# A change to a kernel

A Trainium2 kernel in Tile. Each change is traced through the code before it is run; then its result is given, and at the end why.

## The inputs

From the reference program:

~~~python
D_MODEL = 1024
BATCH = 1
SEQ = 512
DEPTH = 2
DEC_BATCH = 8
DEC_SEQ = 4
PAST_LEN = 4096
PAGE_SIZE = 128
N_MIXERS = 2
N_CONV_LAYERS = (DEPTH + 1) // 2
N_RET_LAYERS = DEPTH // 2
CONV_WIDTH = 3
N_HEADS = 4
QK_DIM = D_MODEL
HEAD_DK = QK_DIM // N_HEADS
V_DIM = 2 * D_MODEL
HEAD_DV = V_DIM // N_HEADS
RET_IN = 2 * QK_DIM + 2 * V_DIM
CHUNK = 128
D_FF = -(-8 * D_MODEL // (3 * 256)) * 256
RMS_EPS = 1e-6
GN_EPS = 1e-6
ROPE_BASE = 10000.0
kernel_name = "hybrid_shortconv_retention_decode_step"
_drawn_inputs = setup_inputs
def setup_inputs(seed: int = 0) -> dict:
    key = jax.random.key(seed)
    ks = jax.random.split(key, 16)
    nrm = jax.random.normal
    D = D_MODEL
    return {
        "x_prompt": nrm(ks[0], (BATCH, SEQ, D), jnp.float32),
        "x_sample": nrm(ks[1], (DEC_BATCH, DEC_SEQ, D), jnp.float32),
        "state_conv": nrm(ks[2], (N_CONV_LAYERS, DEC_BATCH, CONV_WIDTH - 1, D), jnp.float32),
        "state_ret": 0.5 * nrm(ks[3], (N_RET_LAYERS, DEC_BATCH, N_HEADS, HEAD_DK, HEAD_DV), jnp.float32),
        "norm_mix": 1.0 + 0.02 * nrm(ks[4], (DEPTH, D), jnp.float32),
        "norm_ffn": 1.0 + 0.02 * nrm(ks[5], (DEPTH, D), jnp.float32),
        "conv_w_in": nrm(ks[6], (N_CONV_LAYERS, D, 3 * D), jnp.float32) * D ** -0.5,
        "conv_w": nrm(ks[7], (N_CONV_LAYERS, CONV_WIDTH, D), jnp.float32) * CONV_WIDTH ** -0.5,
        "conv_w_out": nrm(ks[8], (N_CONV_LAYERS, D, D), jnp.float32) * D ** -0.5,
        "ret_w_in": nrm(ks[9], (N_RET_LAYERS, D, RET_IN), jnp.float32) * D ** -0.5,
        "ret_gn": 1.0 + 0.02 * nrm(ks[10], (N_RET_LAYERS, V_DIM), jnp.float32),
        "ret_w_out": nrm(ks[11], (N_RET_LAYERS, V_DIM, D), jnp.float32) * V_DIM ** -0.5,
        "ffn_w_gate": nrm(ks[12], (DEPTH, D, D_FF), jnp.float32) * D ** -0.5,
        "ffn_w_up": nrm(ks[13], (DEPTH, D, D_FF), jnp.float32) * D ** -0.5,
        "ffn_w_down": nrm(ks[14], (DEPTH, D_FF, D), jnp.float32) * D_FF ** -0.5,
        "final_norm": 1.0 + 0.02 * nrm(ks[15], (D,), jnp.float32),
    }
def setup_inputs(seed=0):
    import zlib
    import numpy as np
    out = dict(_drawn_inputs(seed))
    spreads = {}
    factors = {'norm_ffn': 3.157, 'ret_gn': 7.439, 'final_norm': 2.848}
    for name, (base, spread) in spreads.items():
        noise = np.random.default_rng([zlib.crc32(name.encode()), seed]).standard_normal(out[name].shape)
        drawn = base * np.exp(spread * noise) if base else spread * noise
        out[name] = __import__('jax').numpy.asarray(drawn.astype(out[name].dtype))
    for name, factor in factors.items():
        out[name] = (out[name] * factor).astype(out[name].dtype)
    return out
~~~

## The kernel

This version passes the check below. Parts that the changes do not touch are left out, as marked.

~~~python
from contextlib import ExitStack
import concourse.bass as bass
import concourse.tile as tile
from concourse import mybir
from concourse._compat import with_exitstack
F32 = mybir.dt.float32
F32R = mybir.dt.float32r
AF = mybir.ActivationFunctionType
ALU = mybir.AluOpType
P = 128
D = 1024
KT = D // P
SEQ = 512
NB = 8
DS = 4
NS = NB * DS
T = SEQ + NS
HT = T // 2
NH = 4
DV = 512
# ... lines 21 to 27 left out
NCONST = 512 + 32 + 2 * P + 4 * P + 2
NVEC = 80
NSLOT = NB * (2 + DS)
TS = NSLOT + SEQ
# ... lines 32 to 41 left out
def hybrid_decode_kernel(ctx: ExitStack, tc: tile.TileContext, a: dict, o: dict):
    nc = tc.nc
    const = ctx.enter_context(tc.tile_pool(name="const", bufs=1))
# ... lines 45 to 64 left out
    def each(fn, pt, *aps):
        if isinstance(pt, list):
            for hf in range(2):
                fn(pt[hf][:, :HT], *[ap[:, hf, :] for ap in aps])
        else:
            fn(pt[:, :, :HT], *aps)
    cb = const.tile([P, NCONST], F32, tag="cb", name="cb")
    mask_p = cb[:, 0:512]
    mask_s = cb[:, 512:544]
    ident = cb[:, 544 : 544 + P]
    mean_w = cb[:, 672 : 672 + P]
    mask_r = cb[:, 1312:1314]
# ... lines 77 to 96 left out
    R = resid.tile([P, 2, HT], F32, tag="R", name="R")
# ... lines 98 to 126 left out
    def project(pt, wh, wl, off, ah, al, first=True, last=True, ks=None, hfs=(0, 1), weave=iter(())):
        ks = list(ks or range(len(ah)))
        for k in ks:
            c = slice(off + k * P, off + (k + 1) * P)
            for i, (w, act) in enumerate(((wh, ah), (wh, al), (wl, ah))):
                for hf in hfs:
                    last_product[0] = nc.tensor.matmul(
                        half(pt, hf)[:, :HT],
                        w[:, c],
                        act[k][:, hf * HT : (hf + 1) * HT],
# ... lines 137 to 176 left out
    def rms_scale(sample=False, pt=None, rest=4):
# ... lines 178 to 195 left out
        for tt, hf, at, lo, hi in (
            (0, 0, 0, 0, P), (1, 0, P, 0, P), (2, 0, 2 * P, 0, HT - 2 * P),
            (2, 1, 0, HT - 2 * P, P), (3, 1, 3 * P - HT, 0, P), (4, 1, SEQ - HT, P - NS, P),
# ... lines 199 to 252 left out
        return {
            1: part(p1, 0), 2: part(p1, 1), 6: part(p2, 0), 5: part(p2, 1),
            7: part(p3, 0), 4: part(p3, 1), 3: part(p4, 0),
        }
    OPERAND = {1: 0, 5: 1, 2: 2, 3: 3, 7: 4, 6: 5, 4: 6}
    class Job:
        def __init__(self, srcs, operand, sw, take, sums=False):
            self.srcs, self.operand, self.sw, self.take, self.sums = srcs, operand, sw, take, sums
        order = (6, 5, 2)
        weave = iter(())
        def prepare(self, adding=False):
            self.w = weights7(*self.srcs, self.sw, adding, self.sums)
        def product(self, out, which, first):
            wh, wl = self.w[which]
            for k in range(KP):
                c = slice(k * P, (k + 1) * P)
                bh, bl = self.operand(k, which)
                for i, (w, b) in enumerate(((wh, bh), (wh, bl), (wl, bh))):
                    last = nc.tensor.matmul(
                        out, w[:, c], b,
                        start=(first and k == 0 and i == 0), stop=(k == KP - 1 and i == 2),
                        skip_group_check=True,
                    )
                if which not in (5, 6, 2):
                    with tc.issue_after(last.ins):
                        next(self.weave, None)
        def begin(self):
            self.a = bank()[:, :HT]
            self.product(self.a, 1, True)
            self.take("u1", self.a)
        def middle(self):
            for which in self.order:
                if which == 6:
                    self.product(self.a, 6, False)
                    self.take("u2", self.a)
                elif which == 5:
                    self.c = bank()[:, :HT]
                    self.product(self.c, 5, True)
                else:
                    self.b = bank()[:, :HT]
                    self.product(self.b, 2, True)
                    self.take("c11", self.b)
            self.product(self.a, 7, False)
            self.take("u3", self.a)
            self.take("c22", self.c)
        def end(self):
            self.product(self.a, 4, False)
            self.take("c21", self.a)
            self.product(self.c, 3, False)
            self.take("c12", self.c)
    def run(jobs, order, after, steps):
        jobs[0].order = order
        jobs[0].begin()
        jobs[0].weave = jobs[1].weave = steps
        for i, job in enumerate(jobs):
            nxt = jobs[i + 1] if i + 1 < len(jobs) else None
            if nxt is not None:
                nxt.prepare()
            job.middle()
            if nxt is not None:
                nxt.begin()
            job.end()
            after(i)
    last_snapshot = [None]
    def summed(dst, finish):
        def take(what, src):
            d = dst()
            at = {"1": d[:, 0, :HT], "2": d[:, 0, HT:], "3": d[:, 1, HT:]}
            if what[0] == "u":
                last_snapshot[0] = nc.scalar.activation(at[what[1]], src, AF.Copy)
            elif what != "c21":
                d = at[{"c11": "1", "c12": "2", "c22": "3"}[what]]
                nc.vector.tensor_add(d, d, src)
            finish(what, src)
        return take
    wide("mmss")
    with ExitStack() as c0:
        low = c0.enter_context(tc.tile_pool(name="cv0", bufs=1, reuse_waits="tile"))
        sw = c0.enter_context(tc.tile_pool(name="cvs", bufs=1, reuse_waits="tile"))
        tp = c0.enter_context(tc.tile_pool(name="cv", bufs=4, reuse_waits="tile"))
# ... lines 333 to 338 stand in the diff
            parts = [slice(0, P), slice(P, KP * P), slice(KP * P, KT * P)]
            nc.sync.dma_start(x[0], a["xT"][0])
            nc.scalar.dma_start(vec, a["vec"])
            pieces[0][2](parts[0])
            pieces[1][2](parts[0], nc.scalar)
            queued = last_load[0]
            pieces[2][2](parts[0])
            with tc.issue_after(queued.ins):
                nc.scalar.activation(R[:, 0, 0:1], ones[:, 0:1], AF.Silu)
            wm = bank()
            for _ in range(WARM):
                nc.tensor.matmul(wm[:, :P], ones, ones, start=True, stop=True)
            steps = [lambda c=slice(hf * HT, (hf + 1) * HT): split_x(0, g_mix(0, 0), c) for hf in range(2)]
            steps[1:1] = [lambda: pieces[0][3](parts[0])]
            steps += [lambda p=p: p[3](parts[0]) for p in pieces[1:]]
            for kt in range(1, KT):
                steps.append(lambda kt=kt: split_x(kt, g_mix(0, kt)))
                nc.sync.dma_start(x[kt], a["xT"][kt])
                if kt in (1, 3):
                    for p in pieces:
                        p[2](parts[1 + kt // 3])
                        steps.append(lambda p=p, kt=kt: p[3](parts[1 + kt // 3]))
            last = steps[0]()
# ... lines 362 to 368 stand in the diff
            pts = [psum() for _ in range(3)]
            for kt in range(KT):
                for p, pt in zip(pieces, pts):
                    project(pt, p[0], p[1], 0, xh, xl, kt == 0, kt == KT - 1, ks=[kt])
            return pts
        def products(f, js, weave=iter(())):
            pts = []
            for j in js:
                wh, wl = load_piece(a["cvin"][3 * f + j], KT * P)
                pt = psum()
                project(pt, wh, wl, 0, xh, xl, weave=weave)
                pts.append(pt)
            return pts
        sums = {}
        def operand_sums(k):
            f = fs[k]
            for j in range(2):
                kt = k + j * KP
                nc.scalar.activation(f[:, 2 * j : 2 * j + 2, :], halves(x[kt]), AF.Copy, scale=g_mix(0, kt))
            b11, b12, b21, b22 = [f[:, j, :] for j in range(4)]
            nc.vector.tensor_sub(b11, b12, b11)
            nc.vector.tensor_sub(b12, b22, b12)
            nc.vector.tensor_sub(b22, b22, b11)
            nc.vector.tensor_sub(b21, b21, b22)
            sums[k] = [one.tile([P, 4, HT], F32R, tag=f"{t}{k}", name=nm(t)) for t in ("oh", "ol")]
            split(*sums[k], f)
        def operand(k, which):
            if which in (1, 2, 3):
                kt, c = k + (KP if which > 1 else 0), slice(HT, T) if which == 3 else slice(0, HT)
                return xh[kt][:, c], xl[kt][:, c]
            return [t[:, {5: 0, 7: 1, 4: 2, 6: 3}[which], :] for t in sums[k]]
        def temp(tag, n=T):
            return tp.tile([P, 2 * TS], F32, tag="t", name=nm(tag))[:, : 2 * n].rearrange("p (a b) -> p a b", a=2)
        def slots(t):
            return t[..., :NSLOT].rearrange("p a (b s) -> p a b s", s=6)
        def tokens(t):
            return t[:, :, SEQ:].rearrange("p a (b s) -> p a b s", s=DS)
# ... lines 406 to 415 stand in the diff
                for j in (1, 2):
                    nc.vector.scalar_tensor_tensor(
                        y[:, i, :], u[:, i, j : j + TS], w_cv(j, f + i), y[:, i, :], op0=ALU.mult, op1=ALU.add
                    )
            if scaled:
                r = R.rearrange("p a b -> p (a b)").unsqueeze(1).to_broadcast([P, 2, T])
                nc.vector.tensor_mul(y[:, :, NSLOT:], y[:, :, NSLOT:], r[:, :, :SEQ])
                nc.vector.tensor_mul(slots(y)[..., :DS], slots(y)[..., :DS], tokens(r))
            return y
        def mixed_in(b, y, f):
            nc.vector.tensor_mul(b[:, :, :SEQ], b[:, :, :SEQ], y[:, :, NSLOT:])
            nc.vector.tensor_mul(tokens(b), tokens(b), slots(y)[..., :DS])
            yhh = low.tile([P, 2, T], F32R, tag=f"y{f // 2}", name=nm("yh"))
            split(yhh, yll[:, f : f + 2, :], b)
            yh.extend(yhh[:, i, :] for i in range(2))
        yh = []
        yll = high.tile([P, KT, T], F32R, tag="yl", name="yl")
# ... lines 433 to 441 stand in the diff
        with ExitStack() as order:
            for last in (last_x[0], last_x[1], last_square[0]):
                order.enter_context(tc.issue_after(last.ins))
            for k in range(KP):
                operand_sums(k)
        nc.vector.tensor_mul(R2, R, R)
        for d, r, j in ((c, R2, 1), (b, R, 0)):
            nc.vector.tensor_mul(halves(d[:, 0, :]), halves(d[:, 0, :]), r)
            each(lambda p, di, ri: nc.vector.tensor_mul(di, p, ri), pts[1][j], halves(d[:, 1, :]), r)
        for i in range(2):
            ph = pts[i][2]
            nc.vector.tensor_mul(u[:, i, NSLOT + 2 : NSLOT + 2 + HT], half(ph, 0)[:, :HT], c[:, i, :HT])
            nc.vector.tensor_mul(u[:, i, NSLOT + 2 + HT :], half(ph, 1)[:, : SEQ - HT], c[:, i, HT:SEQ])
            nc.vector.tensor_mul(
                slots(u)[:, i, :, 2:], half(ph, 1)[:, SEQ - HT : HT].rearrange("p (b s) -> p b s", s=DS),
                tokens(c)[:, i],
            )
        c2, pair = temp("c"), {}
        for i in range(2):
            (pt,) = products(2 + i, [1])
            each(lambda p, di, ri: nc.vector.tensor_mul(di, p, ri), pt, halves(c2[:, i, :]), R2)
        def job(f, j):
            def take(what, src):
                if what == "c21":
                    nc.scalar.activation(pair[j][:, 1, :HT], src, AF.Copy)
                elif what == "c12" and j == 1:
                    r = sqlast.unsqueeze(1).to_broadcast([P, 2, T])
                    nc.vector.tensor_mul(pair[1], pair[1], r)
                elif what == "c12" and j == 2:
                    u = signal()
                    edges(u, f)
                    nc.vector.tensor_mul(u[:, :, NSLOT + 2 :], pair[1][:, :, :SEQ], pair[2][:, :, :SEQ])
                    nc.vector.tensor_mul(slots(u)[..., 2:], tokens(pair[1]), tokens(pair[2]))
                    pair["y"] = taps(u, f)
                elif what == "c12":
                    mixed_in(pair[0], pair["y"], f)
            def dst(fresh=[True]):
                if fresh[0]:
                    fresh[0] = False
                    pair[j] = temp("bch"[j])
                return pair[j]
            return Job([a["cvin"][3 * (f + i) + j] for i in range(2)], operand, sw, summed(dst, take), True)
        pair[1] = c2
        jobs = [job(f, j) for f in range(2, KT, 2) for j in (1, 2, 0) if f > 2 or j != 1]
        jobs[0].prepare()
# ... lines 487 to 492 stand in the diff
            project(early[-1][2], *early[-1][:2], 0, yh, yl, last=False, ks=range(KT - 2))
        for i, n in enumerate(PAIRED[0]):
            if i < 2:
                wh, wl, pt = early[i]
                project(pt, wh, wl, 0, yh, yl, first=False, ks=(KT - 2, KT - 1))
            else:
                wh, wl = load_piece(a["cvout"][n], KT * P)
                pt = psum()
                project(pt, wh, wl, 0, yh, yl)
            residual(n, pt)
    def ffn(layer, next_gain, then=None):
        with ExitStack() as c1:
            tp = c1.enter_context(tc.tile_pool(name=f"ff{layer}", bufs=4, reuse_waits="tile"))
            sw = c1.enter_context(tc.tile_pool(name=f"sw{layer}", bufs=1, reuse_waits="tile"))
            fp = c1.enter_context(tc.tile_pool(name=f"ffp{layer}", bufs=2, reuse_waits="tile"))
            one = c1.enter_context(tc.tile_pool(name=f"ffo{layer}", bufs=1, reuse_waits="tile"))
            lp = c1.enter_context(tc.tile_pool(name=f"ffl{layer}", bufs=1, reuse_waits="tile"))
            def operand_tiles(i, blocks):
                pool = lp if i == KP - 1 else one
                return [pool.tile([P, blocks, HT], F32R, tag=f"{t}{i}", name=nm(t)) for t in ("oh", "ol")]
            oh, ol = zip(*[operand_tiles(i, 7) for i in range(KP)])
            def hidden(m):
                if m == HJ - 1:
                    return [[t[0][:, 2 * i : 2 * i + 2, :].rearrange("p a b -> p (a b)") for i in range(2)] for t in (oh, ol)]
                s = m % KP
                return (xh[s], xh[s + KP]), (xl[s], xl[s + KP])
            def tail(m, g, u):
                hs, ls = hidden(m)
                for i in range(2):
                    split(hs[i], ls[i], u[:, i, :])
            blocks = {}
            def operand(kt):
                k = kt % KP
                if kt < KP:
                    blocks[k] = fp.tile([P, 5, HT], F32, tag="f", name=nm("f"))
                f = blocks[k]
                where = f[:, 0:5:4, :] if kt < KP else f[:, 2:4, :]
                nc.scalar.activation(where, halves(x[kt]), AF.Copy, scale=g_ffn(layer, kt))
                return (operands_left if kt < KP else operands_rest)(f, oh[k], ol[k])
            def gate_up(m):
                made = {}
                def tile2(tag):
                    if tag not in made:
                        made[tag] = tp.tile([P, 2, T], F32, tag="gu", name=nm(tag))
                    return made[tag]
                def gate(what, src):
                    g = tile2("g")
                    r = R.rearrange("p a b -> p (a b)").unsqueeze(1).to_broadcast([P, 2, T])
                    if what == "c21":
                        nc.scalar.activation(g[:, 1, :HT], src, AF.Copy)
                    elif what == "c12":
                        nc.vector.tensor_mul(g, g, r)
                        nc.scalar.activation(g, g, AF.Silu)
                        nc.vector.tensor_mul(g, g, r)
                def up(what, src):
                    g, u = tile2("g"), tile2("u")
                    if what == "c21":
                        nc.vector.tensor_mul(u[:, 1, :HT], src, g[:, 1, :HT])
                    elif what == "c22":
                        nc.vector.tensor_mul(u[:, 1, HT:], u[:, 1, HT:], g[:, 1, HT:])
                    elif what == "c12":
                        nc.vector.tensor_mul(u[:, 0, :], u[:, 0, :], g[:, 0, :])
                        tail(m, g, u)
                return [
                    Job(
                        [a["ffgu"][layer, 2 * j + q] for j in (m, m + HJ)],
                        lambda k, which: [t[k][:, OPERAND[which], :] for t in (oh, ol)], sw,
                        summed(lambda tag="gu"[q]: tile2(tag), (gate, up)[q]),
                    )
                    for q in range(2)
                ]
            def group_acts(ms):
                hl = [hidden(m) for m in ms]
                return [h[i] for i in range(2) for h, _ in hl], [l[i] for i in range(2) for _, l in hl]
            def group_weights(n, ms, spare=False):
                c = slice(ms[0] * P, (ms[-1] + 1) * P)
                w = wts.tile([P, 2, len(ms) * P], F32, tag="w", name=nm("w"))
                for i in range(2):
                    last_load[0] = nc.sync.dma_start(w[:, i, :], a["ffdn"][layer, i * KT + n][:, c])
                wh, wl = parts2(2 * len(ms) * P, *((fp, ("f", "f")) if spare else ()))
# ... lines 573 to 620 left out
            last = groups[-1]
            late = LATE if layer == 1 else 0
            wide("mms" if late else "smm")
            down(last, made_in[: KT - late])
            if layer == 1:
                final(last, group_acts(last), group_weights, fp, tp)
            if then is not None:
                then(tp, fp, sw, operand_tiles)
    def final(ms, acts, group_weights, fp, tp):
        ah, al = acts
        ws = [group_weights(n, ms) for n in range(KT - LATE, KT)]
        sums = {}
        def products(hf):
            c = slice(hf * HT, (hf + 1) * HT)
            for n in range(KT - LATE, KT):
                wh, wl = ws[n - KT + LATE]
                pt = [None, None]
                pt[hf] = bank()
                project(pt, wh, wl, 0, ah, al, hfs=(hf,))
                nc.vector.tensor_add(x[n][:, c], x[n][:, c], half(pt, hf)[:, :HT])
                square_sum(n, tp, "gu", 4, c=c, add=nc.vector)
                yield
        def gained(hf):
            c = slice(hf * HT, (hf + 1) * HT)
            y = [fp.tile([P, 4, HT], F32, tag="f", name=nm("ya")), tp.tile([P, 4, HT], F32, tag="gu", name=nm("yb"))]
            for kt in range(KT):
                with tc.issue_after(last_square[0].ins) if hf and kt == KT - 2 else ExitStack():
                    nc.scalar.activation(y[kt // 4][:, kt % 4, :], x[kt][:, c], AF.Copy, scale=g_fin(kt))
            return y
        def scale(hf):
            pt = bank()
            mq = pt[:, 496:499]
            for i, at in enumerate((0, P, HT - P)):
                cols = slice(hf * HT + at, hf * HT + at + P)
                last_sum[hf] = nc.tensor.matmul(mq[:, i : i + 1], sqacc[:, cols], mean_w[:, 0:1], start=True, stop=True)
            nc.vector.tensor_scalar_add(rN[:, :3], mq, EPS)
            nc.gpsimd.tensor_tensor(rN[:, :3], rN[:, :3], expo[:, :3], op=ALU.pow)
            yield
            for i, (lo, hi) in enumerate(((0, P), (0, P), (3 * P - HT, P))):
                last_spread[0] = spread(pt[:, i * P : i * P + hi - lo], i, lo, hi)
            sums[hf] = pt[:, :HT]
        def out(hf, y, w):
            yy = y[w // 2][:, w % 2 * 2 : w % 2 * 2 + 2, :]
            if w == 0:
                with tc.issue_after(last_square[0].ins):
                    nc.scalar.activation(R[:, hf, :], sums[hf], AF.Copy)
                for i in range(2):
                    nc.gpsimd.tensor_tensor(yy[:, i, :], yy[:, i, :], R[:, hf, :], op=ALU.mult)
            else:
                nc.vector.tensor_mul(yy, yy, sums[hf].unsqueeze(1).to_broadcast([P, 2, HT]))
            q = nc.sync if w % 2 else nc.scalar
            q.dma_start(o["yT"][hf][:, 2 * w : 2 * w + 2], yy)
        last_sum, last_spread = {}, [None]
        def idle(n, ins):
            with tc.issue_after(ins):
                wm = bank()
                for _ in range(n):
                    last_spread[0] = nc.tensor.matmul(wm[:, :P], ones, ones, start=True, stop=True)
        drain(products(0))
        first, second = scale(0), products(1)
        next(second)
        next(first)
        y0 = gained(0)
        drain(second)
        drain(first)
        out(0, y0, 0)
        out(0, y0, 1)
        idle(4, last_spread[0].ins)
        rest = scale(1)
        with tc.issue_after(last_spread[0].ins):
            next(rest)
        idle(5, last_sum[1].ins)
        y1 = gained(1)
        out(0, y0, 2)
        out(0, y0, 3)
        drain(rest)
        for w in range(4):
            out(1, y1, w)
    dram = ctx.enter_context(tc.tile_pool(name="dram", bufs=1, space=bass.MemoryType.DRAM))
    qk_made = [dram.tile([P, 2, T], F32, tag=f"qk{w}", name=nm("qkm")) for w in range(2)]
# ... lines 701 to 706 stand in the diff
        for part in (MADE[:KP], MADE[KP:]):
            for (wh, wl), pt in zip(ws, pts):
                first = part[0] == MADE[0]
                project(pt, wh, wl, 0, xh, xl, first, not first, ks=part, weave=iter(()) if first else steps)
        qs = []
        for dt in range(2):
            qw = load_piece(a["rtqk"][0, dt], KT * P, adding=True)
            qs.append(psum() if dt else [bank(), bank()])
            project(qs[dt], *qw, 0, xh, xl, weave=steps)
        drain(steps)
        made = [tp.tile([P, 2, T], F32, tag="gu", name=nm("qk")) for _ in range(2)]
        for which, two in ((1, pts), (0, qs)):
            for dt, pt in enumerate(two):
                each(lambda p, d: nc.scalar.activation(d, p, AF.Copy), pt, halves(made[which][:, dt, :]))
            nc.scalar.dma_start(qk_made[which], made[which])
        sums = {}
        for i, k in enumerate(MADE[::2]):
            f = fp.tile([P, 4, HT], F32, tag="f", name=nm("f"))
            with ExitStack() as order:
                for last in last_x:
                    order.enter_context(tc.issue_after(last.ins))
                for j in range(2):
                    kt = k + j * KP
                    nc.scalar.activation(f[:, 2 * j : 2 * j + 2, :], halves(x[kt]), AF.Copy, scale=g_mix(1, kt))
                b11, b12, b21, b22 = [f[:, j, :] for j in range(4)]
                nc.vector.tensor_sub(b11, b12, b11)
            nc.vector.tensor_sub(b12, b22, b12)
            nc.vector.tensor_sub(b22, b22, b11)
            nc.vector.tensor_sub(b21, b21, b22)
            sums[k] = operand_tiles((i + 1) % KP, 4)
            split(*sums[k], f)
        def operand(k, which):
            if which in (1, 2, 3):
                kt, c = k + (KP if which > 1 else 0), slice(HT, T) if which == 3 else slice(0, HT)
                return xh[kt][:, c], xl[kt][:, c]
            return [t[:, {5: 0, 7: 1, 4: 2, 6: 3}[which], :] for t in sums[k]]
        def gates(h, n):
            made = {}
            def tile2():
                if not made:
                    made[0] = tp.tile([P, 2, T], F32, tag="gu", name=nm("gate"))
                return made[0]
            def gate(what, src):
                g = tile2()
                if what == "c21":
                    nc.scalar.activation(g[:, 1, :HT], src, AF.Copy)
                elif what == "c12":
                    r = R.rearrange("p a b -> p (a b)").unsqueeze(1).to_broadcast([P, 2, T])
                    nc.vector.tensor_mul(g, g, r)
                    nc.scalar.activation(g, g, AF.Silu)
                    for i in range(2):
                        nc.scalar.activation(g[:, i, :], g[:, i, :], AF.Copy, scale=g_ret(h * 4 + n + i))
                    nc.scalar.dma_start(gate_made[h][:, n : n + 2, :], g)
            return Job([a["rtg"][h, n + i] for i in range(2)], operand, sw, summed(tile2, gate))
        jobs = [gates(h, n) for h in AHEAD for n in (0, 2)]
        jobs[0].prepare()
        run(jobs, (2, 5, 6), lambda i: None, iter(()))
    ffn(0, lambda kt: g_mix(1, kt), ahead)
    with ExitStack() as c2:
        wide("m")
        vp = c2.enter_context(tc.tile_pool(name="rtv", bufs=1, reuse_waits="tile"))
        qp = c2.enter_context(tc.tile_pool(name="rtq", bufs=1, reuse_waits="tile"))
        kp = c2.enter_context(tc.tile_pool(name="rtk", bufs=1, reuse_waits="tile"))
        tp = c2.enter_context(tc.tile_pool(name="rt", bufs=2, reuse_waits="tile"))
        one = c2.enter_context(tc.tile_pool(name="rt1", bufs=1, reuse_waits="tile"))
        sp = c2.enter_context(tc.tile_pool(name="st", bufs=3, reuse_waits="tile"))
        qm = one.tile([P, 2, 4, 2, 8], F32, tag="qm", name="qm")
        scp = one.tile([P, P], F32R, tag="scp", name="scp")
        nc.gpsimd.memset(scp.bitcast(F32), 0.0)
        nc.gpsimd.memset(qm, 0.0)
        places = one.tile([NS, 4, P], F32R, tag="places", name="places")
        with tc.issue_after(last_residual[0].ins):
            nc.vector.tensor_copy(places, cb[:NS, 800 : 800 + 4 * P].rearrange("p (w c) -> p w c", w=4))
        sum4 = one.tile([P, NS], F32R, tag="sum4", name="sum4")
        part4 = one.tile([P, 2, NS], F32, tag="part4", name="part4")
        for i in range(2):
            nc.vector.tensor_add(
                part4[:, i, :], ident[:, 2 * i * NS : (2 * i + 1) * NS], ident[:, (2 * i + 1) * NS : (2 * i + 2) * NS]
            )
        nc.vector.tensor_add(sum4, part4[:, 0, :], part4[:, 1, :])
# ... lines 787 to 809 left out
        def qk_loaded(st):
# ... lines 811 to 813 left out
            for which in (1, 0):
# ... lines 815 to 817 left out
                if which:
                    for hf in range(2):
                        c = slice(hf * HT, (hf + 1) * HT)
                        t = kp.tile([P, 2, HT], F32, tag="rt0", name=nm("rt0"), bufs=1)
# ... lines 822 to 827 left out
        def qk_project(h, st, which, dt, inside=None):
# ... lines 829 to 861 left out
        def value(h, st):
# ... lines 863 to 865 left out
            for c in range(4):
                wh, wl = load_piece(a["rtv"][h, c], 2 * DV, keep=raw)
                for k2 in range(2):
                    kt = 2 * c + k2
                    cw = slice(k2 * DV, (k2 + 1) * DV)
# ... lines 871 to 875 left out
                if c % 2:
                    with tc.issue_after(last.ins):
                        for g in range(4):
                            kt = 2 * c - 2 + g
                            nc.tensor.matmul(
                                pvs[g * NS : (g + 1) * NS, 0, :], xs[:, kt, :],
                                raw[kt // 2][:, kt % 2 * DV : (kt % 2 + 1) * DV],
# ... lines 883 to 897 left out
            v4 = tp.tile([P, 2, DV], F32R, tag="mid", name=nm("v4"), bufs=1)
# ... lines 899 to 904 left out
            v2 = [pool.tile([NS, DV], F32R, tag=f"rt{i}", name=nm("v2"), bufs=1) for i, pool in enumerate((kp, tp))]
            split(*v2, pvs[:NS, 1, :])
            vh = vp.tile([P, 4, DV], F32R, tag="vyh", name=nm("vh"), bufs=1)
            vl = swapped(h == 1, [P, 4, DV], F32R, "vl")
# ... lines 909 to 933 left out
        def state(h, st, c):
            knh, knl, k2 = st["kn"]
            vh, vl, v2 = st["v"]
            if c == 0:
                st["state"] = [bank(), bank()]
                st["mid"] = [
                    tp.tile([P, 2, DV], F32R, tag=t, name=nm("mid"), bufs=1) for t in ("rot0", "mid")
# ... lines 941 to 948 left out
            for dt, pt in enumerate(st["state"]):
                if c == 0:
                    split(st["mid"][0][:, dt, :], st["mid"][1][:, dt, :], pt)
                else:
                    so = tp.tile([P, DV], F32, tag="yn", name=nm("so"), bufs=2)
                    nc.scalar.activation(so, pt, AF.Copy)
                    nc.sync.dma_start(o["retp"][h, dt], so)
        def sample_operands(h, st):
# ... lines 957 to 960 left out
            vs = qp.tile([P, DV], F32R, tag="vs", name=nm("vs"), bufs=1)
# ... lines 962 to 968 left out
        def gate_project(h, st, n):
            if n == 0:
                st["gate"] = []
            if h == NH - 1 and n % 2 == 0:
# ... lines 973 to 984 left out
        def scores(h, st, c):
# ... lines 986 to 990 left out
            cs = slice(c * 256, (c + 1) * 256)
            for i in range(2):
                js = token_tiles(2 * c + i)
                for dt in range(2):
                    mm3(
                        pt[:, i * 256 : (i + 1) * 256], kh[:, dt, js], kl[:, dt, js],
                        qh[:, dt, cs], ql[:, dt, cs], dt == 0, dt == 1,
                    )
            sf = kp.tile([P, 384], F32, tag="rt0", name=nm("sf"), bufs=1)
            nc.vector.tensor_mul(sf[:, :256], pt[:, :256], mask_p[:, :256])
            nc.vector.tensor_mul(sf[:, 256:], pt[:, 384:], mask_p[:, :P])
            split(st["sh"][:, c, :], st["sl"][:, c, :], sf)
        def normalized(src, tag="yn"):
# ... lines 1004 to 1009 left out
            yn = tp.tile([P, DV], F32, tag=tag, name=nm("yn"), bufs=2 if tag == "yn" else 1)
# ... lines 1011 to 1027 left out
        def gated(h, st, yn, it, pt=None):
# ... lines 1029 to 1058 left out
        rets_in = a["rets"].rearrange("(g r) h d p v -> r h d p g v", r=2)
        rets_out = o["rets"].rearrange("(g r) h d p v -> r h d p g v", r=2)
        def states_load(h, st, i):
            r, dt = RD[i]
            S = st["S"][i] = sp.tile([P, 4, DV], F32, tag="S", name=nm("S"))
# ... lines 1064 to 1130 left out
        st = qk_start(0)
        qk_loaded(st)
        older = None
        for h in range(NH):
            more = h + 1 < NH
# ... lines 1136 to 1192 left out
                held_project(h, 2, single=True)
            yn3 = normalized(p3)
            if not more:
                held_project(h, 3)
            gated_pair(h, st, (yns, 4), (yn3, 3))
            if more:
                qk_project(h + 1, nxt, 0, 0)
                qk_project(h + 1, nxt, 0, 1)
            if not more:
                held_project(h, 0, False, single=True)
                held_project(h, 1, False)
                last_project(h, st)
            older, st = st, nxt
    ffn(1, None)
def _tables(np):
    half = P
    inv = np.power(np.float32(10000.0), -np.arange(half, dtype=np.float32) / np.float32(half)).astype(np.float32)
    pos = np.concatenate([np.arange(SEQ), np.tile(PAST + np.arange(DS), NB)]).astype(np.float32)
    ang = (inv[:, None] * pos[None, :]).astype(np.float32).astype(np.float64)
    rope = np.stack([np.cos(ang), np.sin(ang)]).astype(np.float32)
    tp, ts = np.arange(SEQ), np.tile(np.arange(DS), NB)
    gtab = np.zeros((NH, 2, T))
    for h in range(NH):
        g = _gamma(h)
        gtab[h, 0] = np.concatenate([g ** (tp - (SEQ - 1.0)), g ** (ts - (DS - 1.0))])
        gtab[h, 1] = np.concatenate([g ** (SEQ - 1.0 - tp), g ** (DS - 1.0 - ts)]) / 16.0
    gtab = np.ascontiguousarray(np.broadcast_to(gtab[:, None], (NH, P, 2, T))).astype(np.float32)
    cb = np.zeros((P, NCONST), np.float32)
    j = np.arange(P)
    cb[:, 0:512] = np.arange(512)[None, :] >= j[:, None]
    n = np.arange(NS)
    cb[:NS, 512:544] = (n[:, None] // DS == n[None] // DS) & (n[:, None] <= n[None])
    cb[:, 544 : 544 + P] = np.eye(P)
    cb[:, 672 : 672 + P] = 1.0 / D
    here = (n[:, None] // 8 == j[None] // 32) & (n[:, None] % 8 == j[None] % 8)
    place = (j[None] % 32) // 8
    for w, at in enumerate(((0, 2), (1,), (0, 1), (2,))):
        cb[:NS, 800 + w * P : 800 + (w + 1) * P] = here & np.isin(place, at)
    for r in range(2):
        cb[:, 1312 + r] = (j % 8) // 4 == r
    return rope, gtab, cb
def kernel(**inputs):
    import numpy as np
    import concourse.bacc as _bacc
    import concourse.tile as _tile
    from concourse import mybir as _mybir
    from concourse.bass_utils import run_bass_kernel_spmd as _run
    w = {k: np.asarray(v) for k, v in inputs.items()}
    def pieces(m, kt):
        k, n = m.shape
        return m.reshape(kt, P, n // P, P).transpose(2, 1, 0, 3).reshape(n // P, P, kt * P)
    def tiles(v):
        return v.reshape(-1, P).T
    xs = np.concatenate([w["x_prompt"].reshape(SEQ, D), w["x_sample"].reshape(NS, D)])
    rope, gtab, cb = _tables(np)
    cvin = pieces(w["conv_w_in"][0], KT).reshape(3, KT, P, D).transpose(1, 0, 2, 3).reshape(3 * KT, P, D)
    gu = np.stack(
        [
            np.stack([pieces(w["ffn_w_gate"][l], KT), pieces(w["ffn_w_up"][l], KT)], axis=1).reshape(2 * FJ, P, D)
            for l in range(2)
        ]
    )
    dn = np.stack(
        [
            np.concatenate([pieces(w["ffn_w_down"][l][s * HJ * P : (s + 1) * HJ * P], HJ) for s in range(2)])
            for l in range(2)
        ]
    )
    rin = w["ret_w_in"][0]
    q = pieces(rin[:, 0:1024], KT).reshape(NH, 2, P, D)
    k = pieces(rin[:, 1024:2048], KT).reshape(NH, 2, P, D)
    rtv = rin[:, 2048:4096].reshape(4, 2, P, NH, DV).transpose(3, 0, 2, 1, 4).reshape(NH, 4, P, 2 * DV)
    rtg = pieces(rin[:, 4096:6144], KT).reshape(NH, 4, P, D)
    rout = np.stack(
        [pieces(w["ret_w_out"][0][h * DV : (h + 1) * DV], 4) for h in range(NH)]
    ).reshape(NH, 4, 2, P, 512).transpose(0, 1, 3, 2, 4).reshape(NH, 4, P, 1024)
    vec = np.concatenate(
        [
            tiles(w["norm_mix"]), tiles(w["norm_ffn"]), tiles(w["conv_w"][0]), tiles(w["ret_gn"][0]),
            tiles(w["final_norm"]),
# ... lines 1273 to 1280 stand in the diff
        "cvout": pieces(w["conv_w_out"][0], KT), "ffgu": gu, "ffdn": dn, "rope": rope, "gtab": gtab,
# ... lines 1282 to 1288 stand in the diff
    arrays, a, o = {}, {}, {}
    for name, v in ins.items():
        v = np.ascontiguousarray(v)
        arrays[f"in_{name}_dram"] = v
        a[name] = nc.dram_tensor(f"in_{name}_dram", v.shape, f32, kind="ExternalInput").ap()
    for name, shape in outs.items():
        o[name] = nc.dram_tensor(f"out_{name}_dram", shape, f32, kind="ExternalOutput").ap()
    with _tile.TileContext(nc) as tc:
        hybrid_decode_kernel(tc, a, o)
# ... lines 1298 to 1312 stand in the diff
~~~

## The check

Each version is built for the chip and then run in the instruction-level simulator with its race detector on. The run must end, and the outputs must be finite and agree with the reference within bounds. A version can fail by a data race, a semaphore race, a deadlock, NaN or inf, wrong values, a read of memory that it has not written, or a refusal by the build. The simulator fills memory that was never written with NaN and refuses most reads of bytes that still belong to an earlier tile. Tile gives a tile its slot at its first write; tiles of one tag take their slots in the order in which the code first writes them, while other ready work may be reordered; a deadlock over slots is found when the kernel is built.

## Change 1, to the kernel above

~~~diff
--- before.py
+++ after.py
@@ -333,6 +333,8 @@
         one = c0.enter_context(tc.tile_pool(name="cv1", bufs=1, reuse_waits="tile"))
         high = c0.enter_context(tc.tile_pool(name="cv2", bufs=1, side="right", reuse_waits="tile"))
         R2 = halves(sqlast)
+        st = mask_p[:, : KT * NB * 2].rearrange("p (k b s) -> p k b s", k=KT, b=NB)
+        cs = mask_p[:, P : P + KT * 18].rearrange("p (k n) -> p k n", k=KT)
         fs = [low.tile([P, 4, HT], F32, tag=f"y{i}", name=nm("f")) for i in range(KP)]
         def start():
             pieces = [load_piece(a["cvin"][j], KT * P, parts=True) for j in range(3)]
@@ -362,7 +364,8 @@
             for step in steps[1:]:
                 with tc.issue_after(last.ins):
                     last = step()
-            nc.sync.dma_start(cb, a["cb"])
+            nc.sync.dma_start(cb[:, 512:], a["cb"][:, 512:])
+            nc.sync.dma_start(st, a["st"])
             with tc.issue_after(last.ins):
                 for kt in range(KT):
                     square_sum(kt, None, add=nc.vector)
@@ -406,10 +409,13 @@
         def signal():
             return one.tile([P, 2, 2 + TS], F32, tag="u", name=nm("u"))
         def edges(u, f):
-            nc.gpsimd.dma_start(u[:, :, : NSLOT + 2], a["st"][:, f : f + 2, :])
+            nc.gpsimd.memset(u[:, :, NSLOT : NSLOT + 2], 0.0)
+            nc.gpsimd.tensor_copy(slots(u)[..., :2], st[:, f : f + 2])
         def taps(u, f, scaled=True):
-            nc.gpsimd.dma_start(o["conv"][:, f : f + 2, :NSLOT], u[:, :, :NSLOT])
-            nc.gpsimd.dma_start(o["conv"][:, f : f + 2, NSLOT:], u[:, :, TS:])
+            nc.gpsimd.tensor_copy(cs[:, f : f + 2, :2], u[:, :, TS:])
+            nc.gpsimd.tensor_copy(
+                cs[:, f : f + 2, 2:].rearrange("p a (b s) -> p a b s", s=2), slots(u)[..., DS:]
+            )
             y = temp("y", TS)
             for i in range(2):
                 nc.scalar.activation(y[:, i, :], u[:, i, :TS], AF.Copy, scale=w_cv(0, f + i))
@@ -433,9 +439,9 @@
         yl = [yll[:, k, :] for k in range(KT)]
         c, b = temp("c"), temp("b")
         u = signal()
-        edges(u, 0)
         steps = rms_scale()
         pts = [start()]
+        edges(u, 0)
         for d, pt in zip((b, c), pts[0]):
             each(lambda p, di: nc.scalar.activation(di, p, AF.Copy), pt, halves(d[:, 0, :]))
         pts.append(products(1, range(3), steps))
@@ -487,6 +493,7 @@
         mixed_in(b, taps(u, 0, False), 0)
         run(jobs, (2, 5, 6), lambda i: None, iter(()))
         wide("m")
+        nc.gpsimd.dma_start(o["conv"], cs)
         early = []
         for n in PAIRED[0][:2]:
             early.append((*load_piece(a["cvout"][n], KT * P), psum()))
@@ -701,6 +708,7 @@
     gate_made = {h: dram.tile([P, 4, T], F32, tag=f"g{h}", name=nm("gm")) for h in AHEAD}
     def ahead(tp, fp, sw, operand_tiles):
         wide("m")
+        nc.sync.dma_start(mask_p, a["cb"][:, :512])
         steps = rms_scale(True, [bank(), bank()])
         ws = [load_piece(a["rtqk"][0, 2 + dt], KT * P) for dt in range(2)]
         pts = [psum() for _ in ws]
@@ -1273,8 +1281,7 @@
         ],
         axis=1,
     )
-    st = np.zeros((P, KT, NSLOT + 2), np.float32)
-    st[:, :, :NSLOT].reshape(P, KT, NB, 2 + DS)[..., :2] = w["state_conv"][0].reshape(NB, 2, KT, P).transpose(3, 2, 0, 1)
+    st = w["state_conv"][0].reshape(NB, 2, KT, P).transpose(3, 2, 0, 1)
     rets = w["state_ret"][0].reshape(NB, NH, 2, P, DV)
     ins = {
         "xT": xs.T.reshape(KT, P, T), "vec": vec, "cb": cb, "st": st, "cvin": cvin,
@@ -1282,7 +1289,7 @@
         "rtqk": np.concatenate([q, k], axis=1), "rtv": rtv, "rtg": rtg, "rtout": rout, "rets": rets,
     }
     outs = {
-        "yT": (2, P, KT, HT), "conv": (P, KT, NSLOT + 2), "retp": (NH, 2, P, DV), "rets": (NB, NH, 2, P, DV),
+        "yT": (2, P, KT, HT), "conv": (P, KT, 18), "retp": (NH, 2, P, DV), "rets": (NB, NH, 2, P, DV),
     }
     nc = _bacc.Bacc("TRN2", target_bir_lowering=False, num_devices=1)
     f32 = _mybir.dt.float32
@@ -1298,15 +1305,14 @@
     r = _run(nc, [arrays], core_ids=[0])
     got = {name: r.results[0][f"out_{name}_dram"] for name in outs}
     y = got["yT"].transpose(0, 3, 2, 1).reshape(T, D)
-    conv = got["conv"].transpose(2, 1, 0).reshape(NSLOT + 2, D)
-    conv_s = conv[:NSLOT].reshape(NB, 2 + DS, D)[:, DS:]
+    conv = got["conv"].transpose(2, 1, 0).reshape(18, D)
     retp = got["retp"].reshape(1, 1, NH, 256, DV)
     rets_o = got["rets"].reshape(1, NB, NH, 256, DV)
     return (
         np.ascontiguousarray(y[:SEQ]).reshape(1, SEQ, D),
         np.ascontiguousarray(y[SEQ:]).reshape(NB, DS, D),
-        np.ascontiguousarray(conv[NSLOT:]).reshape(1, 1, 2, D),
-        np.ascontiguousarray(conv_s).reshape(1, NB, 2, D),
+        np.ascontiguousarray(conv[:2]).reshape(1, 1, 2, D),
+        np.ascontiguousarray(conv[2:]).reshape(1, NB, 2, D),
         np.ascontiguousarray(retp),
         np.ascontiguousarray(rets_o),
     )
~~~

### Trace

1. The hunks in order.
 - Hunk 1: adds views `st` and `cs` over `mask_p`, that is, over `cb` columns 0:512.
 - Hunk 2: in `start`, the whole-`cb` load becomes a load of columns 512: plus a load of `a["st"]` into `st`.
 - Hunk 3: `edges` replaces a DMA into `u` by a GpSimd memset and copy; `taps` replaces two DMAs to `o["conv"]` by two GpSimd copies into `cs`.
 - Hunk 4: `edges(u, 0)` moves below `pts = [start()]`.
 - Hunk 5: one DMA `o["conv"]` from `cs` after `run`.
 - Hunk 6: `ahead` reloads `mask_p` from `a["cb"][:, :512]`.
 - Hunks 7 to 9: host shapes of `st` and `conv`, and the unpacking.

2. Sizes of the views. `KT * NB * 2` = 8*8*2 = 128, so `st` covers columns 0:128 as [128, 8, 8, 2]. `cs` covers `P : P + KT * 18` = 128:272 as [128, 8, 18]. The two are disjoint and both lie inside 512, clear of `mask_s` at 512. No tile is added, so space does not grow.

3. The split load. `cb` has NCONST = 512 + 32 + 256 + 512 + 2 = 1314 columns, so `cb[:, 512:]` is 802 columns on both sides. Everything named there (`mask_s`, `ident`, `mean_w`, the `places` source at 800, `mask_r` at 1312:1314) is still written by this DMA. Host `st`: reshape(NB, 2, KT, P) then transpose(3, 2, 0, 1) gives (P, KT, NB, 2), which equals the view's shape and element order. The two DMAs write disjoint columns, so nothing has to order them.

4. Is `mask_p` read while it holds state instead of the mask? Its printed readers are the two `tensor_mul` lines in `scores`, which belong to the retention layer. `ffn(0, lambda kt: g_mix(1, kt), ahead)` stands before that layer, and `then(tp, fp, sw, operand_tiles)` calls `ahead` unconditionally. The reload `nc.sync.dma_start(mask_p, a["cb"][:, :512])` therefore precedes `scores` in program order and writes all 512 columns, so the never-written columns 272:512 are filled too. The left-out lines could hold another reader of `mask_p`; none is visible.

5. Does the reload overtake users of `st` and `cs`? It overwrites bytes that the last `edges` copy and the `o["conv"]` DMA read. Both are traced earlier on the same tile `cb`, so the write-after-read is tracked and gets a semaphore wait. The reload runs on the SP queue while the conv DMA is on the Pool queue. The Trainium skill's DMA page says neither queue nor engine orders such a pair and only the completion semaphore does, which is the wait generated here. The SP queue may stall at that wait, but what it waits for is conv work issued earlier, which needs nothing behind the reload. No cycle follows.

6. `edges(u, 0)` after the move. It reads `st`, whose writer is now inside `start()`. `pts = [start()]` runs first in the new order; in the old position the read would have been traced before its write. `u` is first written there instead of before `rms_scale()`. It comes from `one` under tag "u", and no other tile of that tag is written in between. The generator made by `steps = rms_scale()` does not touch `u`.

7. Coverage of `u`. The old DMA filled columns 0:50, zeros included. Now the memset fills 48:50 (`NSLOT` = 48), and the copy fills s = 0,1 of each 6-wide slot from `st[:, f : f + 2]`, [128, 2, 8, 2] on both sides.
 - For f = 0, s = 2..5 are written by `slots(u)[:, i, :, 2:]` for i = 0, 1. Columns 50:322 and 322:562 come from two products: HT = 272, SEQ - HT = 240, and 2 + TS = 562.
 - For f = 2, 4, 6, `slots(u)[..., 2:]` and `u[:, :, NSLOT + 2 :]` cover the same ranges.
 - All writes precede `taps`, whose widest read is `u[:, i, 2 : 2 + TS]`, ending at 562. No unwritten byte is left.

8. `taps` into `cs`. `u[:, :, TS:]` is columns 560:562, shape [128, 2, 2], into `cs[:, f : f + 2, :2]`. `slots(u)[..., DS:]` is s = 4, 5, shape [128, 2, 8, 2]; the destination is 16 columns split with s = 2 into [128, 2, 8, 2]. Both match. Operands are fp32 SBUF to SBUF, the partition comes from dim 0 and at most three free dims follow, so GpSimd may take them; no PSUM is involved.

9. Are consecutive Pool instructions a hazard? The GPSIMD page warns that Q7 cores do not synchronise with each other. Each copy reads and writes the same partitions, so each core touches only its own 16. Memset and copy in `edges` hit disjoint columns. The `o["conv"]` DMA reads `cs` across cores, but that dependency is a tracked read-after-write with a completion wait. Closed.

10. Reuse of `u`. `signal()` has one slot. The next memset of tag "u" must wait for every reader of the old `u`: the tap activation and vector ops, and the two GpSimd copies. All are traced earlier, and the GpSimd copies sit ahead of the next memset on the in-order queue. They wait only for the products into the old `u`. Could the removed DMA's absence leave a reader unsignalled? No: its replacement copies are tracked readers themselves.

11. Is `cs` complete at the output DMA? `taps` runs with f = 0 in `mixed_in(b, taps(u, 0, False), 0)`, before `run`. The jobs cover f = 2, 4, 6, each having j = 2 even when f == 2 drops j == 1, and j == 2 at "c12" calls `taps`. Four calls times two kt give all 8 rows, each 2 + 16 = 18 columns. The DMA follows `run`, so all 144 columns are written. Could the scaling by `sqlast` be an issue? The multiplication order into `u` is unchanged, so the values are those the old DMA sent.

12. Late-binding names: `edges` and `taps` close over `st` and `cs`, and the same function later executes `st = qk_start(0)`. The conv block's calls all happen before that line. `cs = slice(...)` in `scores` is local to `scores`. In `states_load` and others `st` is a parameter. Closed.

13. Host unpacking. `got["conv"]` (P, KT, 18) transposed (2, 1, 0) gives (18, KT, P), reshaped to (18, D) with channel kt*128 + p. Rows 0:2 are the prompt state; rows 2: are b*2 + s, reshaped to (1, 8, 2, D). This agrees with the copies of step 8.

14. Added wait on GpSimd: the first `edges` copy waits for the `st` DMA, queued on SP right behind the constants. A GpSimd op behind it, such as a power in the norm, would be delayed only. That DMA needs no GpSimd result in any printed line, so no deadlock is visible.

15. Weighing. The riskiest new access is the reuse of the mask's bytes, a read by `scores` of columns that held state. The reload in `ahead`, traced after the `o["conv"]` DMA and before the retention layer, closes it. The second is `edges(u, 0)`, closed by its move below `start()`. The residual doubt is a reader of `mask_p` in left-out lines. No fault is found, so the forecast is a pass.

Verdict before the run: it passes the check (chance of passing: 88 in 100).

### Result

The version passed the check. It also gave the right result on a Trainium2 chip.

## Why change 1 passed

A near version read memory that it had not written, or went out of bounds:

~~~text
RuntimeError: Attempt to read data for sbuf tensor cb_67 (id: 6) accessed memory that's uninitialized
~~~

From that version to this one:

~~~diff
--- before.py
+++ after.py
@@ -440,7 +440,7 @@
         c, b = temp("c"), temp("b")
         u = signal()
-        edges(u, 0)
         steps = rms_scale()
         pts = [start()]
+        edges(u, 0)
         for d, pt in zip((b, c), pts[0]):
             each(lambda p, di: nc.scalar.activation(di, p, AF.Copy), pt, halves(d[:, 0, :]))
~~~

The easiest place to break was the first read of `st`, now a view of `cb` columns 0:128. `edges` used to load `u` straight from `a["st"]` in DRAM; now `nc.gpsimd.tensor_copy(slots(u)[..., :2], st[:, f : f + 2])` reads SBUF bytes. Their only writer before that is `nc.sync.dma_start(st, a["st"])`, which stands inside `start()`. Dependencies are traced in the order the code runs, so the copy must be traced after that load. The change does this: `edges(u, 0)` now follows `pts = [start()]`.

The near version kept `edges(u, 0)` before `steps = rms_scale()`, so the copy was traced before the load and nothing made it wait. Its message names `cb_67` and uninitialized memory; the two versions differ only in the place of that call, and the copy of `st` is the only read of `cb` in it.

The other reuse also holds: `nc.sync.dma_start(mask_p, a["cb"][:, :512])` in `ahead` restores the mask after the `o["conv"]` DMA and before `scores`, the printed reader of `mask_p`. The rule on order comes from the code and the message, with the Tile access tracking behind it.

The trace in hindsight. The forecast was right. Step 6 decided it: it says the old position's read "would have been traced before its write", which is the near version's failure, and step 15 ranks it second to the mask reload.

Step 12 leaves out that `start` also closes over `st`, but its conclusion holds. Step 9's "touches only its own 16" fits operands that start at partition 0 on both sides. 

The result settles the doubt in steps 4 and 15 as to this run: any reader of `mask_p` in the left-out lines did no visible harm. It also settles step 14's added wait on GpSimd, since the build and the run ended. Steps 4, 14 and 15 rested partly on left-out lines.

To carry over. When a DRAM source is replaced by a view of an SBUF tile, find the statement that writes that view and check that every read is traced after it, including calls hoisted ahead of the function that does the load. If the view borrows a constant's bytes, check also that the constant is reloaded before its next reader.
